# A change to a kernel

A Trainium2 kernel in raw Bass. Each change is traced through the code before it is run; then its result is given, and at the end why.

## The inputs

From the reference program:

~~~python
D_MODEL = 1024
BATCH = 1
SEQ = 256
DEPTH = 1
D_MIX = D_MODEL
ATTN_HEADS = 8
HEAD_DIM = 64
D_ATTN = ATTN_HEADS * HEAD_DIM
CONV_GROUPS = 8
D_CONV = D_MIX - D_ATTN
CONV_WIDTH = 3
IDX_HEADS = 8
IDX_DIM = 64
MAX_TOPK = 256
Q_BLOCK = 128
PEER_HEADS = 8
PEER_KEYS = 128
PEER_EXPERTS = PEER_KEYS * PEER_KEYS
PEER_HALF = 128
PEER_QDIM = 2 * PEER_HALF
PEER_TOPK = 16
EPS = 1e-6
SPLITS = [D_ATTN, D_ATTN, D_ATTN, D_CONV, D_CONV, D_CONV, IDX_HEADS * IDX_DIM, IDX_DIM, IDX_HEADS]
D_IN = sum(SPLITS)
DEPTH_2 = 2
N_Q_HEADS = 8
N_KV_HEADS = 2
ATTN_WIDTH = N_Q_HEADS * HEAD_DIM
KV_WIDTH = N_KV_HEADS * HEAD_DIM
WINDOW = 128
ATTN_BLOCK = 128
GMLP_GROUPS = 4
GMLP_GROUP_DIM = 128
GMLP_WIDTH = GMLP_GROUPS * GMLP_GROUP_DIM
CHUNK = 128
SPLITS_2 = (ATTN_WIDTH, KV_WIDTH, KV_WIDTH, ATTN_WIDTH,
          GMLP_WIDTH, GMLP_WIDTH, GMLP_WIDTH, D_MODEL, D_MODEL)
IN_WIDTH = sum(SPLITS_2)
ALPHA = (2 * DEPTH_2) ** 0.25
BETA = (8 * DEPTH_2) ** -0.25
LN_EPS = 1e-5
def setup_inputs(seed=0):
    out = dict(first_inputs(seed))
    for name, value in second_inputs(seed + 1).items():
        if name != "x":
            out[name + "_2"] = value
    return out
def setup_inputs(seed=0):
    import zlib
    import numpy as np
    out = dict(_drawn_inputs(seed))
    spreads = {}
    factors = {'norm2_w': 3.552,
     'q_norm_w': 8.0,
     'k_norm_w': 8.0,
     'conv_b': 8.0,
     'attn_out_norm_w': 4.049,
     'conv_out_norm_w': 4.512,
     'b_in_2': 8.0,
     'attn_sinks_2': 58.396,
     'gmlp_ln_g_2': 64.0,
     'gmlp_ln_b_2': 64.0,
     'b_spatial_2': 29.177,
     'b_out_2': 3.041}
    for name, (base, spread) in spreads.items():
        noise = np.random.default_rng([zlib.crc32(name.encode()), seed]).standard_normal(out[name].shape)
        drawn = base * np.exp(spread * noise) if base else spread * noise
        out[name] = __import__('jax').numpy.asarray(drawn.astype(out[name].dtype))
    for name, factor in factors.items():
        out[name] = (out[name] * factor).astype(out[name].dtype)
    return out
~~~

## The kernel

This version passes the check below. Parts that the changes do not touch are left out, as marked.

~~~python
from collections import namedtuple
from contextlib import ExitStack
import concourse.bass as bass
from concourse import mybir
ALU = mybir.AluOpType
ACT = mybir.ActivationFunctionType
AX = mybir.AxisListType.X
F32 = mybir.dt.float32
F32R = mybir.dt.float32r
I32 = mybir.dt.int32
U32 = mybir.dt.uint32
P = 128
T = 256
NT = T // P
D = 1024
KC = D // P
HEADS, DH = 8, 64
HC = HEADS * DH // P
# ... lines 19 to 64 left out
    for n, (name, at, width, chunks) in enumerate(units, BATCH):
# ... lines 66 to 101 left out
def starts(units):
    at = [0]
# ... lines 104 to 109 left out
def uses_of_layer():
    out, piece = [], 0
    def columns(name, n, owner="a"):
# ... lines 113 to 136 left out
USES, PIECES = uses_of_layer()
# ... lines 138 to 146 left out
    for use in USES:
# ... lines 148 to 156 left out
def use(name, i=0):
    return [n for n, z in enumerate(USES) if z.name == name][i]
def groups_of(g):
# ... lines 160 to 162 left out
    at, out = 0, []
# ... lines 164 to 184 left out
class Chain:
    def __init__(self, eng, sem):
        self.eng, self.sem, self.n = eng, sem, 0
# ... lines 188 to 190 left out
    def wait(self, back=0):
        self.eng.wait_ge(self.sem, self.n - back)
    def link(self, ins):
        self.mark(ins)
        self.wait()
def build(nc, a, out):
    ctx = ExitStack()
    with ctx:
        def sb(name, shape, dt=F32):
            return ctx.enter_context(nc.sbuf_tensor(name, shape, dt))
        def sem(name):
            return ctx.enter_context(nc.semaphore(name))
# ... lines 203 to 208 left out
        with ExitStack() as spare_stack:
            spare_stack.enter_context(nc.sbuf_tensor("to_spare", [P, SPARE_AT], F32))
            spare_parts = spare_stack.enter_context(nc.sbuf_tensor("spare_parts", [P, 4, WPIECE], F32R))
        rows = sb("rows", [P, PAIRS, 2 * D])
        xT = sb("xT", [P, KC, T])
        hT = sb("hT", [P, KC, T])
# ... lines 215 to 220 left out
        mod = sb("mod", [P, 48])
        gain = sb("gain", [P, KC])
        scale_bias = sb("scale_bias", [P, KC])
        eps = sb("eps", [P, 2])
# ... lines 225 to 228 left out
        rstd = sb("rstd", [P, T])
# ... lines 230 to 256 left out
        sq = y_place.take(KC * T).rearrange("p (c t) -> p c t", t=T)
# ... lines 258 to 334 left out
        w4.take(D)
        bias8 = w4.take(HEADS * T).rearrange("p (h k) -> p h k", k=T)
        late_rows = w4.take(2 * D)
        lnv_g, lnv_b, out_row = late_rows[:, 0:512], late_rows[:, 512:D], late_rows[:, D:]
        distance = rstd[:, :].bitcast(I32)
        def full(ap):
            return ap.bitcast(F32)
        pj = ctx.enter_context(nc.psum_tensor("pj", [P, 2, 512], F32))
        aux = ctx.enter_context(nc.psum_tensor("aux", [P, 6, 512], F32))
        peer_sum = [aux[:, 2 + 2 * t:4 + 2 * t, :].rearrange("p b n -> p (b n)") for t in range(NT)]
        h2_tok = [pj[:, :, :].rearrange("p b n -> p (b n)"), aux[:, 0:2, :].rearrange("p b n -> p (b n)")]
# ... lines 346 to 354 left out
        squares = sem("squares")
        sums = sem("sums")
        mod_ready = sem("mod_ready")
        std_ready = sem("std_ready")
        h_ready, h_rounded = sem("h_ready"), sem("h_rounded")
        h_scaled = sem("h_scaled")
        proj = sem("proj")
# ... lines 362 to 373 left out
        taken_act, taken_dve = sem("taken_act"), sem("taken_dve")
# ... lines 375 to 377 left out
        u_ready, conv_y, conv_sq, conv_sum, conv_std, conv_done = (
            sem("u_ready"), sem("conv_y"), sem("conv_sq"), sem("conv_sum"), sem("conv_std"), sem("conv_done"))
        def at(l, per, k):
            return k if l is None else l * per + k
        names = ("logits", "negmax", "probs", "p_turned", "p_out", "summed", "y_done")
# ... lines 383 to 388 stand in the diff
        h2_turned = sem("h2_turned")
        routed, gate_exp, dotted, dots_act, weighted, diag_ready = (
            sem("routed"), sem("gate_exp"), sem("dotted"), sem("dots_act"), sem("weighted"), sem("diag_ready"))
        pair_loaded = [sem(f"pair_loaded{s}") for s in range(SLOTS)]
        pair_used = sem("pair_used")
# ... lines 394 to 401 left out
        M1 = len(OWN_1)
        assert len(BANKS_1) % 2 == 0
        def seats(banks):
            out, m = [], 0
            for b, n in enumerate(banks):
                out += [(b, j, m, m + n) for j in range(n)]
                m += n
            return out
        SEATS_1 = seats(BANKS_1)
        assert len(SEATS_1) == M1
        def chunk_out(m, width=T):
            b, j, _, _ = SEATS_1[m]
            z = aux[:, 3 + b, :] if b < BATCH else pj[:, b % 2, :]
            return z[:, j * T:j * T + width]
        conv_sums = chunk_out(M1 - KC + 2)
        def chunk_wait(eng, m):
            eng.wait_ge(proj, SEATS_1[m][3])
        def done(units, token_major):
            n, out = 0, []
            for name, at, width, _ in units:
                for j in range(width // P):
                    if name not in token_major:
                        n += 1
                        out.append(n)
                    else:
                        n += NT if at and j == 0 else 0
                        out.append(n if at else n + 1)
# ... lines 429 to 431 left out
        assert DONE_1[-1] == M1
        def bank_free(pe, m):
            b, j, first, _ = SEATS_1[m]
            if j == 0 and b >= BATCH + 2:
                last = SEATS_1[first - 1][2]
                who = OWN_1[last - 1]
                pe.wait_ge({"a": taken_act, "d": taken_dve}[who], OWN_1[:last].count(who))
# ... lines 439 to 447 left out
        def parts(n):
            piece = PIECES_1[n]
            return [z[:, piece.place % PRING, 0:piece.chunks * P].rearrange("p (k n) -> p k n", n=P) for z in (whi, wlo)]
# ... lines 451 to 458 left out
        def split_hi(act, n):
            if PIECES_1[n].column == 0:
                w_wait(act, PIECES_1[n].unit)
            before = [k for k, z in enumerate(PIECES_1) if z.place <= PIECES_1[n].place - PRING]
            if before:
                act.wait_ge(proj, DONE_1[before[-1]])
            nc.scalar.copy(parts(n)[0], piece_of_unit(n)).then_inc(w_hi, 1)
        def split_lo(eng, who, n):
            assert LO_1[n] == who
            eng.wait_ge(w_hi, n + 1)
            hi, lo = parts(n)
            eng.tensor_tensor(lo, piece_of_unit(n), full(hi), ALU.subtract).then_inc(w_lo[who], 1)
        def split_wait(eng, n):
            eng.wait_ge(w_lo[LO_1[n]], LO_1[:n + 1].count(LO_1[n]))
# ... lines 473 to 500 left out
        def layer_hi(act, l, *pieces):
            for p in pieces:
# ... lines 503 to 512 left out
                nc.scalar.copy(layer_part("hi", l, p), layer_raw(l, p)).then_inc(w_hi, 1)
        def layer_lo(dve, l, *pieces):
            for p in pieces:
                dve.wait_ge(w_hi, len(LO_1) + SPLIT_ORDER.index((l, p)) + 1)
                dve.tensor_tensor(layer_part("lo", l, p), layer_raw(l, p), full(layer_part("hi", l, p)), ALU.subtract).then_inc(w_lo["d"], 1)
# ... lines 518 to 521 left out
        def tile_of(t):
            return slice(t * P, (t + 1) * P)
# ... lines 524 to 545 left out
        def _(sp):
            for z, done_ in zip((slice(0, HC), slice(HC, KC)), x_loaded):
                sp.dma_start(xT[:, z, :], a["xT"][:, z, :]).then_inc(done_, 16)
# ... lines 549 to 564 left out
            for n in LOAD_ORDER:
# ... lines 566 to 571 left out
                if n == LOAD_ORDER[-1]:
                    sp.wait_ge(proj, M1)
# ... lines 574 to 578 left out
                if raw_turn(n) >= RING and n not in OWN_UNITS:
                    was = raw_unit(raw_turn(n) - RING)
                    if was < BATCH:
                        sp.wait_ge(proj, 2 * was + 2)
                    elif was < MIX_UNITS:
                        split_wait(sp, last_piece(was, PIECES_1))
# ... lines 585 to 626 left out
            for t in range(NT):
                for c in range(2):
                    sp.wait_ge(x_normed, (LAYERS - 1) * 2 * NT + 2 * t + c + 1)
                    sp.dma_start(out[tile_of(t), half(c)], res[:, t, half(c)]).then_inc(stored, 16)
            sp.wait_ge(stored, 16 * 2 * NT)
        @block.gpsimd
        def _(pool):
            chain = Chain(pool, pool_chain)
            pool.memset(eps[:, 0:1], RMS_EPS).then_inc(const_ready, 1)
            pool.memset(eps[:, 1:2], LN_EPS).then_inc(const_ready, 1)
            pool.memset(ones[:, :], 1.0).then_inc(const_ready, 1)
            pool.memset(mean[:, :], 1.0 / D).then_inc(const_ready, 1)
# ... lines 639 to 685 left out
            for l in range(1, LAYERS):
                pool.wait_ge(late_rows_loaded, 16 * (l + 1))
                pool.wait_ge(x_normed, l * 2 * NT)
                for t in range(NT):
                    pool.wait_ge(x_turned, (l - 1) * 2 * NT + 2 * t + 2)
                    chain.link(pool.tensor_scalar(res[:, t, :], res[:, t, :], ALPHA, None, ALU.mult))
                    pool.tensor_tensor(res[:, t, :], res[:, t, :], out_row, ALU.add).then_inc(residual, 1)
        @block.scalar
        def _(act):
# ... lines 695 to 698 left out
            for n in range(2):
                act.wait_ge(c_spread, n + 1)
                nc.scalar.activation(cbc[:, n * 512:(n + 1) * 512], pj[:, n, :], ACT.Silu).then_inc(c_silu, 1)
            nc.scalar.activation(warm[:, :], eps[:, 0:1], ACT.Sqrt)
            act.wait_ge(cols_loaded, 16)
            nc.scalar.activation(scale_bias[:, :], cols[:, B_ADA + KC:B_ADA + 2 * KC], ACT.Identity, bias=ones[:, 0:1]).then_inc(mod_ready, 1)
            act.wait_ge(mod_ready, 1)
            act.wait_ge(sums, 1)
            nc.scalar.activation(rstd[:, :], aux[:, 0, 0:T], ACT.Sqrt, bias=eps[:, 0:1], scale=1.0 / D).then_inc(std_ready, 1)
# ... lines 708 to 712 left out
            for c in range(KC):
                act.wait_ge(ada_used, 2 * c + 2)
                nc.scalar.activation(gain[:, c:c + 1], mod[:, KC + c:KC + c + 1], ACT.Identity, bias=scale_bias[:, c:c + 1]).then_inc(mod_ready, 1)
                nc.scalar.activation(mod[:, c:c + 1], mod[:, c:c + 1], ACT.Identity, bias=cols[:, B_ADA + c:B_ADA + c + 1]).then_inc(mod_ready, 1)
                act.wait_ge(h_scaled, c + 1)
                act.wait_ge(mod_ready, 2 * c + 3)
                nc.scalar.activation(hT[:, c, :], hT[:, c, :], ACT.Identity, bias=mod[:, c:c + 1], scale=gain[:, c:c + 1]).then_inc(h_ready, 1)
                act.wait_ge(h_ready, c + 1)
                nc.scalar.copy(xh[:, c, :], hT[:, c, :]).then_inc(h_rounded, 1)
# ... lines 722 to 727 left out
            def take(dst, width=T, sq_to=None):
                m = taken[0]
                taken[0] += 1
                chunk_wait(act, m)
                if sq_to is not None:
                    nc.scalar.activation(sq_to, chunk_out(m, width), ACT.Square).then_inc(qk_sq, 1)
                nc.scalar.copy(dst, chunk_out(m, width)).then_inc(taken_act, 1)
# ... lines 735 to 752 left out
            def qk_root(n):
                act.wait_ge(qk_sum, n + 1)
                nc.scalar.activation(qk_root_[:, n, :], aux[:, n, 0:NT * HEADS], ACT.Sqrt, bias=eps[:, 0:1], scale=1.0 / DH).then_inc(qk_std, 1)
# ... lines 756 to 767 left out
            def exps(s, buf, t, l=None, scale=None, heads=range(HEADS)):
                act.wait_ge(s["negmax"], at(l, NT, t + 1))
                for h in heads:
                    nc.scalar.activation(probs(buf, t, h), probs(buf, t, h), ACT.Exp, bias=smax[:, t, h:h + 1],
                                         scale=scale[:, t, h:h + 1] if scale is not None else 1.0, accum_out=ssum[:, t, h:h + 1]).then_inc(s["probs"], 1)
            def p_out(s, buf, t, l=None):
                for k in range(t + 1):
                    for hh in range(2):
                        b = 2 * t + 2 * k + hh
                        act.wait_ge(s["p_turned"], at(l, 6, b + 1))
# ... lines 778 to 782 left out
            exps(att1, p_buf, 0, scale=inv_q)
# ... lines 784 to 786 left out
            exps(att1, p_buf, 1, scale=inv_q, heads=range(0, HEADS // 2))
            round_to(26)
            exps(att1, p_buf, 1, scale=inv_q, heads=range(HEADS // 2, HEADS))
# ... lines 790 to 792 left out
            for c in range(HC):
                act.wait_ge(conv_y, c + 1)
                nc.scalar.activation(sq[:, c, :], cc[:, c, :], ACT.Square).then_inc(conv_sq, 1)
            nc.scalar.activation(warm[:, :], eps[:, 0:1], ACT.Sqrt)
            p_out(att1, pt_buf, 1)
            def y_root(t):
                act.wait_ge(att1["y_out"], t + 1)
                nc.scalar.activation(qn[:, 2 * t:2 * t + 2, :].rearrange("p c t -> p (c t)"), ytok[:, t, :], ACT.Square, accum_out=ystat[:, t, 0:1]).then_inc(att1["y_sq"], 1)
                act.wait_ge(att1["y_sq"], t + 1)
                nc.scalar.activation(ystat[:, t, 1:2], ystat[:, t, 0:1], ACT.Sqrt, bias=eps[:, 0:1], scale=1.0 / 512) \
                    .then_inc(att1["y_std"], 1)
            def y_hi_part(t):
                ts = slice(t * P, (t + 1) * P)
                act.wait_ge(att1["y_turned"], t + 1)
                for c in range(HC):
                    nc.scalar.activation(yaT[:, c, ts], aux[:, 2 + t, c * P:(c + 1) * P], ACT.Copy,
                                         scale=cols[:, ATT_W + c:ATT_W + c + 1]).then_inc(att1["y_done"], 1)
                act.wait_ge(att1["y_done"], (t + 1) * HC)
                nc.scalar.copy(xh[:, 0:HC, ts], yaT[:, :, ts]).then_inc(mix_hi, 1)
            act.wait_ge(conv_sum, 1)
            nc.scalar.activation(rstd[:, :], conv_sums, ACT.Sqrt, bias=eps[:, 0:1], scale=1.0 / 512).then_inc(conv_std, 1)
            y_root(0)
            round_to(27)
            for c in range(HC):
                act.wait_ge(conv_done, c + 1)
                nc.scalar.copy(xh[:, HC + c, :], cc[:, c, :]).then_inc(mix_hi, 1)
            round_to(28)
            y_root(1)
            y_hi_part(0)
# ... lines 822 to 839 stand in the diff
                    h = hT[:, c, halves_[t]]
                    nc.scalar.activation(h, h, ACT.Identity, bias=mod[:, 3 * KC + c:3 * KC + c + 1]).then_inc(h_ready, 1)
            def score_query(h):
                ts = slice(P if h == 0 else 0, T)
                for s in range(2):
                    act.wait_ge(queries, 2 * h + s + 1)
                    if h >= 2:
                        act.wait_ge(expert_scores, h - 1)
                    nc.scalar.copy(pq[:, h % 2, s, ts], aux[:, 4 + s, ts]).then_inc(queries_out, 1)
            def score_out(h):
                act.wait_ge(expert_scores, h + 1)
# ... lines 851 to 862 stand in the diff
                nc.scalar.activation(gate[g % EXPERTS], top, ACT.Exp, bias=negtop, accum_out=gate_sum[g % EXPERTS]).then_inc(gate_exp, 1)
            for h in range(AHEAD + 1):
                score_query(h)
                score_out(h)
                if h:
                    gate_exps(h - 1)
            def x0_hi(t):
                for c in range(2):
                    act.wait_ge(x_ready, t * KC + 4 * c + 4)
                    nc.scalar.copy(quarter(xh, t, c), quarter(xT, t, c)).then_inc(xh_ready, 1)
            for g in range(NT * EXPERT_HEADS):
                for k, (first, size) in enumerate(groups_of(g)):
                    some = slice(first, first + size)
# ... lines 876 to 878 left out
                    for j in range(first, first + size):
                        if g:
                            act.wait_ge(pair_used, (g - 1) * PICKS + j + 1)
                        nc.scalar.activation(diag[:, j, :], ident[:, :], ACT.Copy, scale=weight[g % 2][:, j:j + 1]).then_inc(diag_ready, 1)
# ... lines 883 to 899 left out
            for l in range(LAYERS):
                def col(n):
                    return lcol[:, l, n:n + 1]
                def take_pair(u, dst, func, bias):
                    wait_filled(act, l, u)
                    nc.scalar.activation(dst[0], bank(u)[:, 0:T], func, bias=col(bias[0]))
                    nc.scalar.activation(dst[1], bank(u)[:, T:], func, bias=col(bias[1])).then_inc(emptied["a"], 1)
                def take_columns(name, i, dst, func, bias):
                    take_pair(use(name, i), [dst[:, 2 * i + j, :] for j in range(2)], func, [bias + 2 * i + j for j in range(2)])
# ... lines 909 to 950 left out
                for t in range(NT):
                    act.wait_ge(vn_stat, l * NT + (t + 1))
                    nc.scalar.activation(mv[:, t, 1:2], mv[:, t, 1:2], ACT.Sqrt, bias=eps[:, 1:2]).then_inc(vn_std, 1)
# ... lines 954 to 980 left out
                for t in range(NT):
                    act.wait_ge(ln_stat, l * NT + t + 1)
                    nc.scalar.activation(mv2[:, t, 1:2], mv2[:, t, 1:2], ACT.Sqrt, bias=eps[:, 1:2]).then_inc(ln_std, 1)
# ... lines 984 to 990 left out
        def _(pe):
# ... lines 992 to 994 left out
            def next_pieces(n):
                first = piece[0]
                piece[0] += n
                for k in range(first, first + n):
                    split_wait(pe, k)
                return first
            def by_parts(o, w, x, start=True, stop=True, skip=False):
                mm(o, w[0], x[0], start=start, stop=False, skip_group_check=skip)
                mm(o, w[0], x[1], start=False, stop=False, skip_group_check=skip)
                return mm(o, w[1], x[0], start=False, stop=stop, skip_group_check=skip)
# ... lines 1005 to 1012 left out
            def whole(x, n, between=None, done=1):
                for _ in range(n):
                    hi, lo = parts(next_pieces(1))
                    chunks = hi.shape[1]
                    m = chunk[0]
                    chunk[0] += 1
                    bank_free(pe, m)
                    for k in range(chunks):
                        ins = by_parts(chunk_out(m), (hi[:, k, :], lo[:, k, :]), x(k), k == 0, k == chunks - 1)
                        if between:
                            between(k)
                    ins.then_inc(proj, done)
            def token_major(x):
                m = chunk[0]
                chunk[0] += NT
                for half_ in range(2):
                    w = part_pairs(next_pieces(2))
                    for t in range(NT):
# ... lines 1031 to 1036 left out
                        if half_ == 1:
                            ins.then_inc(proj, 1)
            def keep_busy(n, b):
                pe.wait_ge(const_ready, 13)
                for _ in range(n):
                    mm(aux[:, b, 0:2 * P], ident[:, :], wsT[:, 0:2, :].rearrange("p g t -> p (g t)"), start=True, stop=True)
            pe.wait_ge(const_ready, 3)
            pe.wait_ge(c_loaded, 16)
            for n in range(2):
                mm(pj[:, n, :], ones[0:1, :], cbc[0:1, n * 512:(n + 1) * 512], start=True, stop=True).then_inc(c_spread, 1)
# ... lines 1047 to 1055 left out
            def first_products(k, n):
# ... lines 1057 to 1059 left out
                for j in range(1 if n == 2 else 2):
                    ins = mm(chunk_out(m + j), w[:, k, j * P:(j + 1) * P], hT[:, k, :], start=(k == 0 and j == 0), stop=(k == KC - 1),
                             skip_group_check=True)
                    if k == KC - 1 and n < 2:
                        ins.then_inc(proj, 1)
                if n == 2:
# ... lines 1066 to 1068 left out
                    if k == KC - 1:
                        ins.then_inc(proj, 2)
# ... lines 1071 to 1123 left out
            def turn_p(s, buf, l=None):
                for t in range(NT):
                    if l is None:
                        pe.wait_ge(s["probs"], (t + 1) * HEADS)
                    else:
                        pe.wait_ge(s["p_normed"], at(l, NT, t + 1))
# ... lines 1130 to 1135 left out
            def sum_v(s, buf, v, l=None, tiles=range(NT)):
                for t in tiles:
                    pe.wait_ge(s["p_out"], at(l, 6, 2 if t == 0 else 6))
# ... lines 1139 to 1142 left out
            def sum_v_by_groups(l):
                for t in range(NT):
                    pe.wait_ge(att2["p_out"], at(l, 6, 2 if t == 0 else 6))
# ... lines 1146 to 1150 left out
            def turn_y(s, y, l=None, tiles=range(NT)):
                for t in tiles:
                    pe.wait_ge(s["y_ready"], at(l, NT, t + 1))
# ... lines 1154 to 1159 left out
            whole(h_in, 4)
            whole(h_in, 4)
# ... lines 1162 to 1164 left out
            sum_v(att1, pt_buf, v_of_head, tiles=(0, ))
            bank_free(pe, M1 - KC + 2)
            for c in range(HC):
                pe.wait_ge(conv_sq, c + 1)
                ins = mm(conv_sums, ones[:, :], sq[:, c, :], start=(c == 0), stop=(c == HC - 1))
            ins.then_inc(conv_sum, 1)
            sum_v(att1, pt_buf, v_of_head, tiles=(1, ))
            turn_y(att1, ytok, tiles=(0, ))
            mixed_in = input_parts(mix_split, lambda k: k - HC + 1 if k >= HC else HC + NT)
            out_0, first_piece = chunk[0], piece[0]
            chunk[0], piece[0] = out_0 + HELD, first_piece + HELD
            def held_out(n, k):
                hi, lo = parts(first_piece + n)
                return by_parts(chunk_out(out_0 + n), (hi[:, k, :], lo[:, k, :]), mixed_in(k), start=(k == HC and n % 2 == 0), stop=(k == HC - 1), skip=True)
            pe.wait_ge(conv_std, 1)
            bank_free(pe, out_0)
            split_wait(pe, first_piece)
            split_wait(pe, first_piece + 1)
# ... lines 1183 to 1185 left out
            turn_y(att1, ytok, tiles=(1, ))
            bank_free(pe, out_0 + 2)
            for n in range(2, HELD):
                split_wait(pe, first_piece + n)
                for k in range(HC, KC):
                    held_out(n, k)
            for n in range(HELD):
# ... lines 1193 to 1210 stand in the diff
                ins.then_inc(h2_turned, 1)
            def score_query(h):
                n = UNITS_1.index(queries_of(h))
                w_wait(pe, n)
                w = w_slot(n)
                ts = slice(P if h == 0 else 0, T)
                for s in range(2):
                    if h:
                        pe.wait_ge(queries_out, 2 * h + s - 1)
                    for k in range(KC):
                        ins = mm(aux[:, 4 + s, ts], w[:, k, s * P:(s + 1) * P], hT[:, k, ts], start=(k == 0), stop=(k == KC - 1))
# ... lines 1222 to 1234 left out
            def sum_pair(t, n):
                pe.wait_ge(diag_ready, n + 1)
                for c in range(KC):
                    ins = mm(peer_sum[t][:, c * P:(c + 1) * P], pair(n)[:, D + c * P:D + (c + 1) * P], diag[:, n % PICKS, :],
                             start=(n % (EXPERT_HEADS * PICKS) == 0 and c % 4 == 0), stop=False, skip_group_check=True)
                ins.then_inc(pair_used, 1)
            def early_scores_of_head_0():
                w_wait(pe, UNITS_1.index(queries_of(0)))
                w = w_slot(UNITS_1.index(queries_of(0)))
                for s in range(2):
                    for k in range(KC):
                        if s == 0:
                            pe.wait_ge(h_ready, KC + k + 1)
                        ins = mm(aux[:, 4 + s, 0:P], w[:, k, s * P:(s + 1) * P], hT[:, k, 0:P], start=(k == 0), stop=(k == KC - 1))
# ... lines 1249 to 1254 stand in the diff
                ins.then_inc(early_scores, 1)
            def x_tile(l, t):
                def ready(c):
                    pe.wait_ge(x_split, l * 2 * NT + 2 * t + c + 1)
                return xh, xl, ready
            def rows_pass(l, u, hi, lo, ready, at_=None, last_piece_behind=None):
                ts, last = tile_of(USES[u].tile), 2 * len(USES[u].pieces) - 1
                for i, p in enumerate(USES[u].pieces):
# ... lines 1263 to 1269 left out
                    w_hi_, w_lo_ = layer_part("hi", l, p), layer_part("lo", l, p)
                    for j in range(2):
                        k = 2 * i + j
                        if k % 4 == 0:
                            ready(k // 4)
                        mm(bank(u), hi[:, k, ts], w_hi_[:, j, :], start=(k == 0), stop=False)
# ... lines 1276 to 1282 stand in the diff
            pe.wait_ge(h_ready, 3 * KC)
            score_query(0)
            pe.wait_ge(early_scores_out, 1)
            score_keys(0)
            for h in range(1, AHEAD + 1):
                score_query(h)
                score_keys(h)
            for g in range(NT * EXPERT_HEADS):
# ... lines 1291 to 1293 left out
                for k, (first, size) in enumerate(groups_of(g)):
# ... lines 1295 to 1304 left out
            for l in range(LAYERS):
# ... lines 1306 to 1313 left out
                def columns_pass(u):
                    wait_bank_free(pe, l, u)
                    for j, p in enumerate(USES[u].pieces):
                        wait_lo(pe, l, p)
                        w_hi_, w_lo_ = layer_part("hi", l, p), layer_part("lo", l, p)
                        for k in range(KC):
                            ins = by_parts(bank(u)[:, j * T:(j + 1) * T], (w_hi_[:, k, :], w_lo_[:, k, :]), (xh[:, k, :], xl[:, k, :]),
# ... lines 1321 to 1394 left out
        def _(dve):
            v = nc.vector
            chain = Chain(dve, dve_chain)
            def ada_dots(lo, hi):
                for n in range(lo, hi):
# ... lines 1400 to 1402 left out
                    v.tensor_tensor_reduce(tile, tile, cbc, 1.0, 0.0, ALU.mult, ALU.add,
                                           mod[:, ada_column(n):ada_column(n) + 1]).then_inc(ada_used, 1)
            def ada_bias(lo, hi):
                dve.wait_ge(ada_used, hi)
                chain.link(v.tensor_tensor(mod[:, lo:hi], mod[:, lo:hi], cols[:, B_ADA + lo:B_ADA + hi], ALU.add))
            def last_ada_tiles():
                dve.wait_ge(last_ada_loaded, 16)
                for c in range(LAST_TILES):
                    tile = last_ada[:, c, :]
                    v.tensor_tensor_reduce(tile, tile, cbc, 1.0, 0.0, ALU.mult, ALU.add,
                                           mod[:, RING_TILES + c:RING_TILES + c + 1]).then_inc(last_ada_used, 1)
                dve.wait_ge(ada_used, RING_TILES)
                dve.wait_ge(last_ada_used, LAST_TILES)
                chain.link(v.tensor_tensor(mod[:, LAST_ADA:], mod[:, LAST_ADA:], cols[:, B_ADA + LAST_ADA:B_ADA + 6 * KC], ALU.add))
            def part(n):
                return mod[:, n * KC:(n + 1) * KC]
# ... lines 1419 to 1431 stand in the diff
            dve.wait_ge(c_silu, 2)
            lowered = [0]
            def low_to(n):
                for k in range(lowered[0], n):
                    split_lo(dve, "d", k)
                lowered[0] = n
            def h_low(c):
                dve.wait_ge(h_rounded, c + 1)
                v.tensor_tensor(xl[:, c, :], hT[:, c, :], full(xh[:, c, :]), ALU.subtract).then_inc(h_split, 1)
            dve.wait_ge(const_ready, 3)
            def scale_h(lo, hi):
                for c in range(lo, hi):
                    v.scalar_tensor_tensor(hT[:, c, :], xT[:, c, :], cols[:, N1W + c:N1W + c + 1], rstd[:, :], ALU.mult, ALU.mult).then_inc(h_scaled, 1)
            ada_dots(0, 3)
            dve.wait_ge(std_ready, 1)
            chain.link(v.reciprocal(rstd[:, :], rstd[:, :]))
# ... lines 1448 to 1463 left out
            for n in range(HEADS):
                for t in range(NT):
# ... lines 1466 to 1470 left out
                    else:
                        chain.wait(back=1)
                        chain.mark(v.scalar_tensor_tensor(score[t], r, w, score[t], ALU.mult, ALU.add))
# ... lines 1474 to 1501 left out
            v.reciprocal(inv_k[:, :], qk_root_[:, 1, :]).then_inc(qk_inv, 1)
# ... lines 1503 to 1514 left out
            def mask_logits(s, buf, bias, t, l=None, scale=ATT_SCALE):
                for h in heads_of(t):
                    dve.wait_ge(s["logits"], at(l, 6, banks_done(t, h)))
# ... lines 1518 to 1530 left out
            def over_sums(s, y, t, l=None):
                chain.link(v.reciprocal(ssum[:, t, :], ssum[:, t, :]))
                dve.wait_ge(s["summed"], at(l, NT, t + 1))
# ... lines 1534 to 1536 left out
            for c in range(HC):
                dve.wait_ge(u_ready, c + 1)
                chain.mark(v.tensor_scalar(cc[:, c, :], u[:, c, 2:T + 2], cols[:, CONV_W + 2 * HC + c:CONV_W + 2 * HC + c + 1],
                                           cols[:, CONV_B + c:CONV_B + c + 1], ALU.mult, ALU.add))
            for tap in (1, 0):
                for c in range(HC):
                    chain.wait(back=HC - 1)
                    chain.mark(v.scalar_tensor_tensor(cc[:, c, :], u[:, c, tap:T + tap], cols[:, CONV_W + tap * HC + c:CONV_W + tap * HC + c + 1],
                                                      cc[:, c, :], ALU.mult, ALU.add))
# ... lines 1546 to 1555 left out
            def y_normed(t):
                dve.wait_ge(att1["y_std"], t + 1)
                chain.link(v.reciprocal(ystat[:, t, 1:2], ystat[:, t, 1:2]))
# ... lines 1559 to 1562 left out
            def y_low(t):
                ts = slice(t * P, (t + 1) * P)
                dve.wait_ge(mix_hi, HC + t + 1)
                v.tensor_tensor(xl[:, 0:HC, ts], yaT[:, :, ts], full(xh[:, 0:HC, ts]), ALU.subtract).then_inc(mix_split, 1)
# ... lines 1567 to 1569 left out
            chain.link(v.reciprocal(rstd[:, :], rstd[:, :]))
            for c in range(HC):
                v.scalar_tensor_tensor(cc[:, c, :], cc[:, c, :], cols[:, CNV_W + c:CNV_W + c + 1], rstd[:, :], ALU.mult, ALU.mult) \
# ... lines 1573 to 1581 left out
            y_low(0)
            y_low(1)
            ada_dots(38, 40)
            ada_bias(3 * KC, 5 * KC)
            second_gain()
            for c in range(KC):
# ... lines 1588 to 1609 stand in the diff
                n = len(lists)
                for half in range(2):
                    hs = slice(8 * half, 8 * half + 8)
                    for k, (src, rest, values, index) in enumerate(lists):
                        if half:
                            chain.wait(back=2 * (n - 1) - k)
                        chain.mark(v.max(values[:, hs], rest if half else src))
                    for k, (src, rest, values, index) in enumerate(lists):
# ... lines 1618 to 1628 left out
            def route_pairs(g):
                chain.link(v.tensor_tensor(combo.rearrange("p (k n) -> p k n", n=PICKS),
                                           half_top[:, 0, :].unsqueeze(2).broadcast_to([P, PICKS, PICKS]),
                                           half_top[:, 1, :].unsqueeze(1).broadcast_to([P, PICKS, PICKS]), ALU.add))
# ... lines 1633 to 1636 left out
            def route_experts(g):
                chain.mark(v.tensor_scalar(place[:, 0, :], pos, 4, None, ALU.logical_shift_right))
                chain.link(v.tensor_scalar(place[:, 1, :], pos, PICKS - 1, None, ALU.bitwise_and))
                rows_ = hit.rearrange("p s k n -> p (s k) n")
                chain.link(v.tensor_tensor(rows_, count16[:, :].unsqueeze(1).broadcast_to([P, 2 * PICKS, PICKS]),
                                           flat2(place).unsqueeze(2).broadcast_to([P, 2 * PICKS, PICKS]), ALU.is_equal))
                chain.link(v.tensor_tensor(hit, hit, half_idx.unsqueeze(2).broadcast_to([P, 2, PICKS, PICKS]), ALU.mult))
                chain.link(v.tensor_reduce(flat2(picked), rows_, AX, ALU.add))
                if g >= EXPERTS:
                    dve.wait_ge(pair_used, (g - EXPERTS + 1) * PICKS)
                v.scalar_tensor_tensor(expert[g % EXPERTS], picked[:, 0, :], float(KEYS), picked[:, 1, :], ALU.mult, ALU.add).then_inc(routed, 1)
# ... lines 1648 to 1651 left out
            def dot(g, j):
                n = g * PICKS + j
                dve.wait_ge(pair_loaded[n % SLOTS], 16 * (n // SLOTS + 1))
                row = pair(n)[:, 0:D]
                v.tensor_tensor_reduce(row, row, h2_tok[g // EXPERT_HEADS], 1.0, 0.0, ALU.mult, ALU.add,
# ... lines 1657 to 1662 left out
            def x0_low(t):
                for c in range(2):
                    dve.wait_ge(xh_ready, 2 * t + c + 1)
                    v.tensor_tensor(quarter(xl, t, c), quarter(xT, t, c), full(quarter(xh, t, c)), ALU.subtract).then_inc(x_split, 1)
# ... lines 1667 to 1711 left out
            for l in range(LAYERS):
                def vg_add(t):
                    wait_filled(dve, l, use("vg", t))
                    dve.wait_ge(vg_rows_loaded, 16)
                    v.tensor_tensor(vg[:, t, :], bank(use("vg", t)), vg_rows[:, l, :], ALU.add).then_inc(emptied["d"], 1)
                def gate_add(name, c, t):
# ... lines 1718 to 1720 left out
                    v.tensor_tensor(z[:, t, half(c)], bank(u), row[:, half(c)], ALU.add).then_inc(emptied["d"], 1)
# ... lines 1722 to 1727 left out
                def merge(c, t):
                    branch("bg", c, t)
                    wait_emptied(dve, l, use("bg", 2 * c + t))
                    v.tensor_tensor(sga[:, t, half(c)], sga[:, t, half(c)], sgg[:, t, half(c)], ALU.add).then_inc(gated, 1)
# ... lines 1732 to 1734 left out
                def add_out(c, t):
# ... lines 1736 to 1742 left out
                    v.tensor_tensor(z, bank(u), z, ALU.add).then_inc(emptied["d"], 1)
                    wait_emptied(dve, l, u)
                    chain.mark(v.bn_stats(bn2[:, t, c, :], z))
                def layer_norm(t):
# ... lines 1747 to 1751 left out
                    for c in range(2):
# ... lines 1753 to 1755 left out
                        v.scalar_tensor_tensor(z, z, mv2[:, t, 1:2], norm_rows[:, D + c * 512:D + (c + 1) * 512], ALU.mult, ALU.add).then_inc(x_normed, 1)
# ... lines 1757 to 1781 left out
                for t in range(NT):
# ... lines 1783 to 1787 left out
                    v.tensor_tensor(ssink[:, t, :], smax[:, t, :], sk, ALU.add).then_inc(att2["sink_in"], 1)
# ... lines 1789 to 1795 left out
                for t in range(NT):
                    dve.wait_ge(att2["sink_exp"], l * NT + (t + 1))
                    dve.wait_ge(att2["probs"], at(l, NT * HEADS, (t + 1) * HEADS))
# ... lines 1799 to 1805 left out
                for t in range(NT):
# ... lines 1807 to 1810 left out
                    v.scalar_tensor_tensor(z, z, mv[:, t, 1:2], lnv_b, ALU.mult, ALU.add).then_inc(vn_ready, 1)
# ... lines 1812 to 1820 left out
                for t in range(NT):
                    dve.wait_ge(att2["summed"], l * NT + (t + 1))
                    v.tensor_tensor(za[:, :, tile_of(t)], by_chunk(aux[:, t, :]), za[:, :, tile_of(t)], ALU.mult).then_inc(att2["y_done"], 1)
# ... lines 1824 to 1827 left out
                for t in range(NT):
                    chain.wait(back=NT - 1 - t)
                    v.tensor_tensor(ug[:, :, tile_of(t)], zg[:, :, tile_of(t)], ug[:, :, tile_of(t)], ALU.mult).then_inc(yg_ready, 1)
# ... lines 1831 to 1881 left out
        for name, at, width, chunks in plan:
# ... lines 1883 to 1898 left out
        for kind, name, at, k in UNITS_2:
# ... lines 1900 to 1937 left out
~~~

## The check

Each version is built for the chip and then run in the instruction-level simulator with its race detector on. The run must end, and the outputs must be finite and agree with the reference within bounds. A version can fail by a data race, a semaphore race, a deadlock, NaN or inf, wrong values, a read of memory that it has not written, or a refusal by the build. The simulator fills memory that was never written with NaN and refuses most reads of bytes that still belong to an earlier tile.

## Change 1, to the kernel above

~~~diff
--- before.py
+++ after.py
@@ -383,6 +383,7 @@
         att1 = {s: sem(f"att1_{s}") for s in names + ("y_ready", "y_out", "y_sq", "y_std", "y_turned")}
         att2 = {s: sem(f"att2_{s}") for s in names + ("sink_in", "sink_exp", "p_normed")}
         queries, queries_out = sem("queries"), sem("queries_out")
+        first_tile_out = sem("first_tile_out")
         early_added, early_query, early_query_out, early_scores, early_scores_out = (
             sem("early_added"), sem("early_query"), sem("early_query_out"), sem("early_scores"), sem("early_scores_out"))
         expert_scores, scores_out = sem("expert_scores"), sem("scores_out")
@@ -822,18 +823,21 @@
             y_hi_part(1)
             round_to(29)
             halves_ = [slice(t * P, (t + 1) * P) for t in range(NT)]
-            for c in range(KC - 1):
+            for c in range(KC - 2):
                 act.wait_ge(taken_dve, c + 1)
                 nc.scalar.activation(sq[:, c, :], xT[:, c, :], ACT.Square).then_inc(squares, 1)
                 if c in (1, 3):
                     round_to(31 if c == 1 else 32)
-            act.wait_ge(early_added, 1)
-            nc.scalar.activation(sq[:, KC - 1, 0:P], xT[:, KC - 1, 0:P], ACT.Square).then_inc(squares, 1)
-            act.wait_ge(taken_dve, KC)
-            nc.scalar.activation(sq[:, KC - 1, P:T], xT[:, KC - 1, P:T], ACT.Square).then_inc(squares, 1)
-            for t, ts in enumerate(halves_):
+            def last_squares(t):
+                for c in (KC - 2, KC - 1):
+                    if t == 0:
+                        act.wait_ge(early_added, c - KC + 3)
+                    else:
+                        act.wait_ge(taken_dve, c + 1)
+                    nc.scalar.activation(sq[:, c, halves_[t]], xT[:, c, halves_[t]], ACT.Square).then_inc(squares, 1)
+            def x_root(t):
                 act.wait_ge(sums, 2 + t)
-                nc.scalar.activation(rstd[:, ts], aux[:, 2 + t, 0:P], ACT.Sqrt, bias=eps[:, 0:1], scale=1.0 / D).then_inc(std_ready, 1)
+                nc.scalar.activation(rstd[:, halves_[t]], aux[:, 2 + t, 0:P], ACT.Sqrt, bias=eps[:, 0:1], scale=1.0 / D).then_inc(std_ready, 1)
             def shift(t):
                 for c in range(KC):
                     act.wait_ge(h_scaled, (1 + t) * KC + c + 1)
@@ -851,12 +855,16 @@
                 first = 1 if h == 0 else 0
                 nc.scalar.copy(s_all[:, h + first * EXPERT_HEADS::EXPERT_HEADS, :],
                                aux[:, h % 2, first * 2 * KEYS:].rearrange("p (n k) -> p n k", k=2 * KEYS)).then_inc(scores_out, 1)
+            last_squares(0)
+            x_root(0)
             shift(0)
+            last_squares(1)
             for s in range(2):
                 act.wait_ge(early_query, s + 1)
                 nc.scalar.copy(pq[:, 0, s, 0:P], aux[:, 4 + s, 0:P]).then_inc(early_query_out, 1)
             act.wait_ge(early_scores, 1)
             nc.scalar.copy(s_all[:, 0, :], aux[:, 0, 0:2 * KEYS]).then_inc(early_scores_out, 1)
+            x_root(1)
             shift(1)
             def gate_exps(g):
                 act.wait_ge(routed, g + 1)
@@ -1193,18 +1201,30 @@
                 for k in range(HC):
                     ins = held_out(n, k)
                 ins.then_inc(proj, 1)
-            def out_sums(*columns):
+            def out_tile(t, *columns):
+                for c in columns:
+                    m, n = out_0 + c, first_piece + c
+                    if t == 0:
+                        bank_free(pe, m)
+                        split_wait(pe, n)
+                    hi, lo = parts(n)
+                    for k in range(KC):
+                        ins = by_parts(chunk_out(m)[:, tile_of(t)], (hi[:, k, :], lo[:, k, :]), [z[:, tile_of(t)] for z in mixed_in(k)], k == 0, k == KC - 1)
+                    ins.then_inc(proj if t else first_tile_out, 1)
+            def out_sums(*columns, tiles=range(NT)):
                 for k in columns:
-                    for t in range(NT):
-                        pe.wait_ge(squares, k + 1 if k < KC - 1 else KC + t)
+                    for t in tiles:
+                        pe.wait_ge(squares, k + 1 if k < KC - 2 else k + 1 + 2 * t)
                         ins = mm(aux[:, 2 + t, 0:P], ones[:, :], sq[:, k, t * P:(t + 1) * P], start=(k == 0), stop=(k == KC - 1))
                         if k == KC - 1:
                             ins.then_inc(sums, 1)
             whole(mixed_in, 2)
             out_sums(0, 1, 2, 3)
-            whole(mixed_in, 2)
+            out_tile(0, 6, 7)
             out_sums(4, 5)
-            out_sums(6, 7)
+            out_tile(1, 6)
+            out_sums(6, 7, tiles=(0, ))
+            out_tile(1, 7)
             def turn_h2(t):
                 for c in range(KC):
                     ins = nc.tensor.transpose(h2_tok[t][:, c * P:(c + 1) * P], hT[:, c, t * P:(t + 1) * P], ident[:, :])
@@ -1249,6 +1269,7 @@
                     ins.then_inc(early_query, 1)
                 n = UNITS_1.index(keys_of(0))
                 w_wait(pe, n)
+                out_sums(6, 7, tiles=(1, ))
                 for s in range(2):
                     pe.wait_ge(early_query_out, s + 1)
                     ins = mm(aux[:, 0, s * KEYS:(s + 1) * KEYS], pq[:, 0, s, 0:P], w_slot(n)[:, 0, s * KEYS:(s + 1) * KEYS], start=True, stop=True)
@@ -1276,7 +1297,6 @@
                         mm(bank(u), lo[:, k, ts], w_hi_[:, j, :], start=False, stop=False)
                         ins = mm(bank(u), hi[:, k, ts], w_lo_[:, j, :], start=False, stop=(k == last))
                     ins.then_inc(steps, 1)
-            keep_busy(4, 1)
             early_scores_of_head_0()
             pe.wait_ge(taken_dve, KC)
             turn_h2(0)
@@ -1419,13 +1439,12 @@
             def second_gain():
                 chain.link(v.tensor_scalar(gain[:, :], part(4), 1.0, None, ALU.add))
                 chain.link(v.tensor_tensor(gain[:, :], gain[:, :], cols[:, N2W:N2W + KC], ALU.mult))
-            def second_norm():
-                for t in range(NT):
-                    ts = slice(t * P, (t + 1) * P)
-                    dve.wait_ge(std_ready, 2 + t)
-                    chain.link(v.reciprocal(rstd[:, ts], rstd[:, ts]))
-                    for c in range(KC):
-                        v.scalar_tensor_tensor(hT[:, c, ts], xT[:, c, ts], gain[:, c:c + 1], rstd[:, ts], ALU.mult, ALU.mult).then_inc(h_scaled, 1)
+            def second_norm(t):
+                ts = slice(t * P, (t + 1) * P)
+                dve.wait_ge(std_ready, 2 + t)
+                chain.link(v.reciprocal(rstd[:, ts], rstd[:, ts]))
+                for c in range(KC):
+                    v.scalar_tensor_tensor(hT[:, c, ts], xT[:, c, ts], gain[:, c:c + 1], rstd[:, ts], ALU.mult, ALU.mult).then_inc(h_scaled, 1)
             for z, x_in in zip((slice(0, HC), slice(HC, KC)), x_loaded):
                 dve.wait_ge(x_in, 16)
                 v.tensor_tensor(sq[:, z, :], xT[:, z, :], xT[:, z, :], ALU.mult).then_inc(x_squares, 1)
@@ -1588,22 +1607,26 @@
                 if c in (2, 4):
                     low_to(28 + c)
                 m = M1 - KC + c
-                chunk_wait(dve, m)
-                if c < KC - 1:
+                if c < KC - 2:
+                    chunk_wait(dve, m)
                     v.scalar_tensor_tensor(xT[:, c, :], chunk_out(m), mod[:, 2 * KC + c:2 * KC + c + 1], xT[:, c, :], ALU.mult, ALU.add) \
                         .then_inc(taken_dve, 1)
                     if c in (2, 3):
                         ada_dots(38 + c, 39 + c)
                     elif c in (4, 5):
                         ada_dots(34 + 2 * c, 36 + 2 * c)
-                else:
-                    for t in range(NT):
-                        ts = slice(t * P, (t + 1) * P)
-                        v.scalar_tensor_tensor(xT[:, c, ts], chunk_out(m)[:, ts], mod[:, 2 * KC + c:2 * KC + c + 1], xT[:, c, ts], ALU.mult, ALU.add) \
-                            .then_inc(taken_dve if t else early_added, 1)
-            dve.wait_ge(early_added, 1)
-            dve.wait_ge(taken_dve, KC)
-            second_norm()
+            for t in range(NT):
+                ts = slice(t * P, (t + 1) * P)
+                for c in (KC - 2, KC - 1):
+                    m = M1 - KC + c
+                    if t == 0:
+                        dve.wait_ge(first_tile_out, c - KC + 3)
+                    else:
+                        chunk_wait(dve, m)
+                    v.scalar_tensor_tensor(xT[:, c, ts], chunk_out(m)[:, ts], mod[:, 2 * KC + c:2 * KC + c + 1], xT[:, c, ts], ALU.mult, ALU.add) \
+                        .then_inc(taken_dve if t else early_added, 1)
+                dve.wait_ge(*((taken_dve, KC) if t else (early_added, 2)))
+                second_norm(t)
             def flat2(ap):
                 return ap.rearrange("p s k -> p (s k)")
             def top16(*lists):
~~~

### Trace

1. Hunks in order.
 - Semaphore `first_tile_out` is added.
 - ACT: squares of columns 6 and 7 are split by tile in `last_squares(t)`; `x_root(t)` writes a half of `rstd` from `aux` bank 2+t.
 - ACT order becomes `last_squares(0)`, `x_root(0)`, `shift(0)`, `last_squares(1)`, early query and score copies, `x_root(1)`, `shift(1)`.
 - PE: `out_tile(t, ...)` replaces `whole(mixed_in, 2)` for out columns 6 and 7; `out_sums` gains `tiles` and new `squares` thresholds.
 - PE: `out_sums(6, 7, tiles=(1, ))` moves into `early_scores_of_head_0`; `keep_busy(4, 1)` goes.
 - DVE: `second_norm(t)` takes one tile; columns 6 and 7 are added by tile, waiting on `first_tile_out` for tile 0 and on `proj` for tile 1.

2. Counts of `squares`. ACT increments once for each of columns 0 to 5 (values 1 to 6), then tile 0 columns 6, 7 (7, 8), then tile 1 columns 6, 7 (9, 10). The PE waits `k + 1 if k < KC - 2 else k + 1 + 2 * t`: k=0 gives 1, k=5 gives 6, k=6 gives 7 or 9, k=7 gives 8 or 10. Exact. `sums` gets its increment at k=7 for tile 0 and later for tile 1, matching `act.wait_ge(sums, 2 + t)` above the earlier `sums` of 1.

3. Counts of `proj`. Columns 0 to 5 of out bring it to M1-2. `out_tile(0, 6, 7)` increments only `first_tile_out` (1, 2). `out_tile(1, 6)` and `out_tile(1, 7)` bring `proj` to M1-1 and M1. DVE tile 0 waits `c - KC + 3`: c=6 gives 1, c=7 gives 2. `early_added` reaches 2 and `taken_dve` reaches 8; `last_squares` waits 1, 2 for tile 0 and 7, 8 for tile 1. Each counter has one incrementing engine, so no wait here can be met by increments of mixed sources. The Trainium skill (TensorE) says matmuls complete in program order, so `first_tile_out` values are unambiguous.

4. Is there a cycle of waits? The PE finishes `out_tile(0, 6, 7)` once pieces 6 and 7 are split; DVE's `low_to(32)` stands before its c=4 add, which needs only columns 4 and 5. `out_sums(4, 5)` needs DVE columns 4, 5. `out_tile(1, 6)` has no printed wait. Then tile 0 sums need `early_added` 2, which needs `first_tile_out` 2. `out_tile(1, 7)` raises `proj` to M1. DVE, in `second_norm(0)`, needs `std_ready` 2 from `x_root(0)`, whose sums are already issued. ACT `shift(0)` follows `h_scaled`, then `last_squares(1)` follows the DVE tile 1 adds. The PE early query needs `shift(0)`, then tile 1 sums need `squares` 9 and 10, already reachable. ACT then takes the queries and scores before `x_root(1)`. No cycle.

5. Does `second_norm(0)` read `xT` columns 0 to 5 too early, now that only `early_added` 2 is waited for? `std_ready` 2 follows `sums` 2, which follows all tile 0 squares, each after its `taken_dve`. The chain through ACT and PE closes it. `rstd` halves are disjoint between `x_root(1)` and tile 0 use.

6. Accumulation flags in the bank of column 6. Each `out_tile` group runs k=0 to 7 without another matmul into that bank between. `start` at k=0 clears written bits but not data, so the finished tile 0 values survive the start of tile 1. The sums of tiles 0 and 1 lie in `aux` banks 2 and 3, so the open tile 1 group is not cleared by tile 0. Values are not damaged by flags.

7. Who reads the bank of column 6 while the PE writes it? `chunk_out` maps these late seats to `pj[:, b % 2, :]`, and column 6 occupies T=256 fp32 (1 KiB) inside one 2 KiB bank, both tiles together. DVE reads `chunk_out(m)[:, ts]` for tile 0 after `first_tile_out` 1. The PE writes `chunk_out(m)[:, tile_of(1)]` of the same column in `out_tile(1, 6)`. All 128 partitions are touched by both, so all four quadrants match.

8. What orders these two? For t=1, `out_tile` skips `if t == 0: bank_free(pe, m)`, so the only wait in front is the one in `out_sums(4, 5)`: `squares` 6. That proves only that DVE column 5 is added. DVE still has `ada_dots(44, 46)` after column 5, then the tile 0 reads of columns 6 and 7. `first_tile_out` is already 2 by then, as it precedes `out_sums(4, 5)` in PE order. Nothing makes the DVE reads wait for `proj` M1-1, and nothing makes the PE wait for `early_added`. Thus the 24 matmuls of `out_tile(1, 6)` (8 k by 3) are free to overlap the DVE read of column 6 tile 0.

9. Are the disjoint columns enough? The Trainium skill (PSUM) states that a TensorE write and a VectorE read in one bank and quadrant at once raise `PSUM_COLLISION`, disjoint columns included, and that PSUM is to be guarded by bank and quadrant. The unchanged design does so: `chunk_wait` waits `SEATS_1[m][3]`, the end of the whole bank's chunks. The replaced code read column 7 by halves only after that wait.

10. A second instance: `BANKS_1` is left out, so whether columns 6 and 7 share a bank is not printed. If they do, the tile 0 matmuls of column 7 may also meet the read of column 6, and the read of column 7 meets `out_tile(1, 6)`. The finding in step 8 needs no sharing, because column 6 tile 0 and tile 1 are one seat.

11. `out_tile(1, 7)` is different: it stands after `out_sums(6, 7, tiles=(0, ))`, which waits `squares` 8 and hence `early_added` 2. All tile 0 reads are done. That one is ordered.

12. The removed `keep_busy` wrote only `aux` bank 1, whose contents no printed line reads. `turn_h2(0)` writes both `pj` banks after `pe.wait_ge(taken_dve, KC)`, so the tile 1 reads are finished. `mixed_in(k)` slices are legal moving operands of 128 columns. `chunk[0]` and `piece[0]` are no longer advanced for columns 6 and 7; no printed later line uses them.

13. Ranking: deadlock, counts and values close. The unordered same-bank pair of step 8 (PE `out_tile(1, 6)` against the DVE tile 0 add of column 6) stands on the printed lines and needs no unusual schedule, since the PE is released before DVE's last `ada_dots`. The remaining doubt is whether the detector judges by bank or only by bytes. The forecast is a data race in the form of a PSUM bank conflict.

Verdict before the run: it fails with a data race (chance of passing: 20 in 100).

### Result

The version failed with a data race.

~~~text
PsumBankConflict: PSUM bank conflict (core 0): DVE READ(pj) and the earlier PE WRITE(pj) both use PSUM bank 1, partitions 0-31, and nothing orders them: the earlier instruction is PE instruction #963 and engine DVE is only synchronized with PE instructions through #944.
Prior Instruction I-4260 :  PE Matmult out=[dt.float32@pj_set+768:[[1024, 128], [1, 128]]] in=[dt.float32r@xh_set+1536:[[2048, 128], [1, 128]], dt.float32r@whi_set+3840:[[4096, 128], [1, 128]]] start_tensor_calc=False stop_tensor_calc=False tile_size=(128, 128) tile_position=(0, 0) 
Current Instruction I-9593 : DVE TensorScalarPtr wait:S[first_tile_out]>=1 out=[dt.float32@xT_set+1536:[[2048, 128], [1, 128]]] in=[dt.float32@pj_set+512:[[1024, 128], [1, 128]], dt.float32@mod_set+22:[[48, 128], [1, 1]], dt.float32@xT_set+1536:[[2048, 128], [1, 128]]] op0=AluOpType.mult reverse0=False op1=AluOpType.add reverse1=False apply_transpose=False is_tensor_scalar_addr=False is_scalar_tensor_tensor=True is_tensor_tensor_scan=False negate_second_output=False  update:S[early_added]++1
~~~

## Trying a fix

Step 10's conditional case is real: `pj+512` is column 6 and `pj+768` column 7, both bank 1; PE #963 lies past the `first_tile_out` increment at #944. DVE must wait for both tile 0 columns. Step 8's reverse side needs PE to wait for both DVE reads.

~~~diff
--- before.py
+++ after.py
@@ -1223,4 +1223,5 @@
             out_tile(0, 6, 7)
             out_sums(4, 5)
+            pe.wait_ge(early_added, 2)
             out_tile(1, 6)
             out_sums(6, 7, tiles=(0, ))
@@ -1621,5 +1622,5 @@
                     m = M1 - KC + c
                     if t == 0:
-                        dve.wait_ge(first_tile_out, c - KC + 3)
+                        dve.wait_ge(first_tile_out, 2)
                     else:
                         chunk_wait(dve, m)
~~~

Count 2 puts DVE's tile 0 reads after both columns' matmuls; `early_added` 2 puts tile 1's writes after those reads. For tile 1, `chunk_wait` waits for the whole bank. The DVE adds need nothing behind the new PE wait, so no cycle arises. What remains is a hidden overlap: `sq` of tile 1 is now read by PE while ACT writes `pq`, and their places are not fully printed. Chance of passing: 82 in 100.

The patched version passed the check.

The run bears out the pair of waits: the check passes with both in place. Neither hunk was run alone: the message names only a pair that the DVE wait orders, and the need for the PE wait rests on step 8. The patched version was not run on a chip. "The DVE adds need nothing behind the new PE wait" holds for tile 0 alone; the tile 1 adds wait for `out_tile(1, 7)`. Given up are the overlap of column 6's tile 0 add with column 7's tile 0 matmuls and that of both tile 0 adds with `out_tile(1, 6)`.

## Why change 1 failed

The PSUM page of the Trainium skill asks for order by bank and quadrant: a TensorE write and a VectorE read there at once raise `PSUM_COLLISION`, disjoint columns included, and colliding reads mostly return wrong data. Before the change, `chunk_wait` held DVE until the bank's last chunk was done. A run on a chip can give wrong results when the two overlap (not run).

The trace in hindsight. Steps 7 to 9 gave the rule: same bank, disjoint columns, no order. The message names the pair that step 10 held as a second instance rather than step 8's `out_tile(1, 6)`, and its offsets settle the shared bank that step 10 left open. Steps 6 and 11 hold. One clause of step 12 is false as worded: printed lines do read `aux` bank 1, for example `by_chunk(aux[:, t, :])` at t=1; this has no part in the failure. In step 8, "already 2 by then" holds for the PE at `out_tile(1, 6)` but is not assured at DVE's column 6 read: the DVE adds of columns 4 and 5 wait for `proj`, not for `out_sums(4, 5)`, so that read can come while column 7's tile 0 matmuls still run. In step 5, "each after its `taken_dve`" is false for the tile 0 squares of columns 6 and 7, which wait for `early_added`; its conclusion stands.

To carry over. When a PSUM result is handed over in parts, check that the consumer's wait covers every earlier matmul into that bank and quadrant, including neighbouring columns, and that later writes there wait for the read.
